# A change to a kernel

A Trainium2 kernel in raw Bass. Each change is traced through the code before it is run; then its result is given, and at the end why.

## The inputs

From the reference program:

~~~python
D_MODEL = 1024
BATCH = 1
SEQ = 256
DEPTH = 2
GRID_W = 64
CTX_LEN = 256
N_MIXERS = 2
N_A_LAYERS = (DEPTH + 1) // 2
N_B_LAYERS = DEPTH // 2
D_FF = 2816
N_MOD = 9
EPS = 1e-6
ROPE_BASE = 10000.0
Q_BLOCK = 128
NEG_INF = -1e30
A_HEADS = 8
A_HEAD_DIM = 64
A_V_DIM = 2 * A_HEAD_DIM
A_QKV_COLS = 3 * A_HEADS * A_V_DIM
A_WIDTH = A_HEADS * A_V_DIM
B_Q_HEADS = 16
B_KV_HEADS = 4
B_HEAD_DIM = 64
B_GROUP = B_Q_HEADS // B_KV_HEADS
B_QKV_COLS = (B_Q_HEADS + 2 * B_KV_HEADS) * B_HEAD_DIM
B_WIDTH = B_Q_HEADS * B_HEAD_DIM
WINDOW = 128
BAND_BLOCK = 128
N_BRANCH = 4
A_HEADS_2 = 4
A_HEAD_DIM_2 = 128
A_WIDTH_2 = A_HEADS_2 * A_HEAD_DIM_2
IDX_HEADS = 4
IDX_DIM = 64
TOPK_MAX = 256
CB_WIDTH = 512
CB_CONV = 31
CC_WIDTH = 512
CC_CONV = 3
SB_HEADS = 4
SB_HEAD_DIM = 128
SB_WIDTH = SB_HEADS * SB_HEAD_DIM
FFN_CONV = 3
ROPE_THETA = 500000.0
ROT_FRACTION_DIV = 4
BLOCK_Q = 128
NORM_EPS = 1e-6
N_IN = sum(SPLIT_SIZES)
_drawn_inputs = setup_inputs
def setup_inputs(seed=0):
    out = dict(first_inputs(seed))
    for name, value in second_inputs(seed + 1).items():
        if name != "x":
            out[name + "_2"] = value
    return out
def setup_inputs(seed=0):
    import zlib
    import numpy as np
    out = dict(_drawn_inputs(seed))
    spreads = {}
    factors = {'b_q_gain': 6.836,
     'b_k_gain': 6.495,
     'b_sink': 8.0,
     'g_qa_2': 7.305,
     'g_ka_2': 6.951,
     'g_kidx_2': 3.006,
     'cb_conv_b_2': 2.858,
     'cb_ln_b_2': 5.791}
    for name, (base, spread) in spreads.items():
        noise = np.random.default_rng([zlib.crc32(name.encode()), seed]).standard_normal(out[name].shape)
        drawn = base * np.exp(spread * noise) if base else spread * noise
        out[name] = __import__('jax').numpy.asarray(drawn.astype(out[name].dtype))
    for name, factor in factors.items():
        out[name] = (out[name] * factor).astype(out[name].dtype)
    return out
~~~

## The kernel

This version passes the check below. Parts that the changes do not touch are left out, as marked.

~~~python
import math
from collections import Counter
import numpy as np
import concourse.bass as bass
from concourse import mybir
from concourse.alu_op_type import AluOpType as ALU
F32 = mybir.dt.float32
F32R = mybir.dt.float32r
I32 = mybir.dt.int32
ACT = mybir.ActivationFunctionType
AX = mybir.AxisListType.X
P = 128
D = 1024
KC = D // P
SEQ = 256
CTX = 256
BOTH = SEQ + CTX
# ... lines 18 to 21 left out
HALF = FC // 2
# ... lines 23 to 28 left out
B_KV_HEADS = 4
B_GROUP = B_Q_HEADS // B_KV_HEADS
HD = 64
# ... lines 32 to 40 left out
RAWS = 4
# ... lines 42 to 47 left out
for _name, _w in (("aq", 512), ("ak", 512), ("av", 512), ("iq", 256), ("ik", 64), ("iw", 4), ("glu", 1024),
                  ("cc", 1536), ("sb", 1536), ("gate", 4096)):
# ... lines 50 to 54 left out
def _vec(name, width):
    global _at
    VEC[name] = (_at, width)
    _at += width
_vec("cond", KC * 2)
for _l in range(DEPTH):
# ... lines 61 to 83 stand in the diff
        o, w = CON[name]
        c[:, o:o + w] = np.asarray(a, np.float32).reshape(P, w)
    lane = np.arange(P)
# ... lines 87 to 103 stand in the diff
    t = np.arange(SEQ)
    row, col = (t // GRID_W).astype(np.float32), (t % GRID_W).astype(np.float32)
    ang = np.zeros((HD, SEQ), np.float32)
    for d in range(HD):
# ... lines 108 to 114 stand in the diff
    put("band", band)
    causal = np.zeros((P, 2, SEQ), np.float32)
    for q in range(2):
        causal[:, q, :] = np.where(t[None, :] <= q * P + lane[:, None], 0.0, LOWEST)
    put("causal", causal)
    put("fold", lane[:, None] % 32 == np.arange(2)[None, :])
    for name, dim in (("freq128", P), ("freq64", HD)):
        rot = dim // 4
        half = rot // 2
# ... lines 124 to 130 stand in the diff
    return c
class Run:
    def __init__(self, name, n, kc, cols, src, by, dmas=1, first=0):
        self.name, self.n, self.kc, self.cols, self.src, self.by = name, n, kc, cols, src, by
        self.dmas, self.first = dmas, first
class Unit:
    def __init__(self, run, j):
        self.run, self.j, self.at = run, j, run.first + j
        self.t0 = run.t0 + j
        self.slot = self.t0 % RING
        self.low = self.t0 % RAWS
        self.count = self.t0 + 1
        self.out = run.f0 + j + 1
def build(nc, x_t, vecs, consts, positions, cond_rows, ada_first, ada_t, pre_wi, pre_wo, post_wi, post_wo, a_w_qkv, a_w_o, b_w_qkv, b_w_o,
# ... lines 145 to 155 left out
    unit_done, hi_ready, lo_ready = (nc.alloc_semaphore(n) for n in ("unit_done", "hi_ready", "lo_ready"))
    stages, counts = [], {}
    units, psum_users, program, ada_units, chunks = [], [], [], [], []
    class Stage:
        def __init__(self, kind, run=None, N=SEQ, h=None, name=None, l=None, gate=None, gain=None, waits=(), x=None, ready=None,
                     after=None, mod=None, layer=None, which=None, wi=None, wo=None, dim=None, dest=None, ch0=0, rot=None, cos=None,
                     sin=None, tiles=None, items=(), scale=None, v=None, out=None, per=None,
                     pair=None, i=None, filler=None, steps=(), conv=None, next=None, early=0, runs=(), beside=(), late=(), pos=0, ahead=None):
            self.late, self.behind, self.angles, self.taps = late, None, None, None
            self.pos, self.select, self.centre, self.late_from = pos, None, None, None
            self.tail = stages[-1] if stages and stages[-1].kind == "heads" else None
            self.opens = stages[-1] if stages and stages[-1].kind == "norm" else None
            self.deferred, self.raw, self.again = None, False, None
            self.leads = None
            self.beside, self.ahead, self.follows, self.begun = beside, ahead, None, 0
            self.kind, self.run, self.N, self.h, self.name, self.l, self.x = kind, run, N, h, name, l, x
            self.gate, self.gain, self.waits, self.ready, self.after, self.mod = gate, gain, waits, ready, after, mod
            self.layer, self.which, self.wi, self.wo, self.pair = layer, which, wi, wo, pair
            self.dim, self.dest, self.ch0, self.rot, self.cos, self.sin = dim, dest, ch0, rot, cos, sin
            self.tiles, self.items, self.scale, self.v, self.i = tiles, items, scale, v, i
            self.out, self.per, self.filler, self.runs, self.steps, self.conv, self.next, self.early = out, per, filler, runs, steps, conv, next, early
            self.b = Counter(counts)
            if kind != "mods":
                stages.append(self)
        def takes(self, **events):
            for name, n in events.items():
                counts[name] = counts.get(name, 0) + n
            return self
    def add(run, filler=()):
        run.t0 = len(units)
        units.extend((run, j) for j in range(run.n))
        run.free = "psum_read_" + run.by
        run.f0 = counts.get(run.free, 0)
        psum_users.extend((run.free, run.f0 + j + 1) for j in range(run.n))
        counts[run.free] = run.f0 + run.n
        for j in range(run.n):
            program.extend(("chunk", a.first + k) for a, k in share_of(filler, j, run.n))
            program.append(("unit", run.t0 + j))
        return run
# ... lines 195 to 198 left out
        run = Run("ada", len(which) * PER_MOD, ADA_K, ADA_COLS, ada_src, None)
        run.t0 = 0
        ada_units.extend((run, j) for j in range(run.n))
# ... lines 202 to 216 left out
        return s.takes(ada_done=run.n, ada_rows=2 * len(which), ada_turned=len(which), mods_summed=len(which),
                       mods_ready=sum(w in (1, 2, 4, 7, 8) for w in which))
    def mods(layer, which):
        s = Stage("mods", layer=layer, which=which)
        s.first = len(chunks)
        s.steps = [(w, c) for w in which for c in range(KC)]
        chunks.extend((layer, w * KC + c) for w, c in s.steps)
        return s.takes(dot_done=2 * len(s.steps), mods_kept=len(which), mods_ready=sum(w in (1, 2, 4, 7, 8) for w in which))
# ... lines 225 to 234 left out
        return s.takes(squares_ready=sums, square_added=sums, square_summed=len(s.parts), log_ready=len(s.parts),
                       rstd_ready=len(s.parts), lat_done=len(s.parts) - 1 and 2, lat_kept=len(s.parts) - 1 and 2)
    def norm(N, after, mod=None, gain=None, before="ffn_in", raw=False):
# ... lines 238 to 241 left out
        s.takes(h_lo=n, h_hi_act=n)
        s.takes(**({} if raw else dict(h_scaled=n)))
        if after is not None:
            after.next = s
        s.h = ("h_lo", s.b["h_lo"], s)
# ... lines 247 to 252 stand in the diff
        s.h = ("h_lo", s.b["h_lo"], s)
        norms.append(s.h)
        return s
    def ffn(N, wi, wo, gate, fills=((), (), (), ())):
        for half in range(2):
            filler = [mods(layer, which) for layer, which in fills[2 * half]]
            wi_run = add(Run("wi", HALF, KC, 2 * P, two_of(wi, half * HALF * P, wi, D_FF + half * HALF * P), "dve", 2), filler)
            first = Stage("ffn_in", N=N, run=wi_run, h=norms[-1], filler=filler).takes(silu_ready=HALF, act_hi=HALF, act_lo=HALF)
            filler = [mods(layer, which) for layer, which in fills[2 * half + 1]]
            wo_run = add(Run("wo", KC, HALF, P, cols_of(wo, 0, P, half * HALF, HALF), "dve"), filler)
            last = Stage("proj", run=wo_run, N=N, gate=gate, x="act", ready=("act_lo", first.b["act_lo"]), filler=filler)
# ... lines 264 to 275 stand in the diff
    def plan_layer0():
        first = statistics(BOTH, None)
        ada(range(0, 2)).first = first
        program.append(("begin", 0))
        norm(BOTH, None, mod=(0, 0))
# ... lines 281 to 289 stand in the diff
        s.takes(scores_ready=2 * NI, score_max=NI, neg_max=NI, probs_ready=2 * NI, prob_sums=NI,
                prob2_scaled=NI, attn_ready=NI, attn_turned=NI, turned_copied=NI, out_head=A_HEADS, out_kept=A_HEADS,
                lam_step=4, lam_exp=1, out_squares=A_HEADS, out_sums=A_HEADS, out_log=A_HEADS, out_rstd=A_HEADS, out_full=A_HEADS, out_hi=A_HEADS, out_ready=A_HEADS)
        run = add(Run("dwo", 4, KC, 2 * P, cols_of(a_w_o[0], 0, 2 * P), "dve"))
        x = Stage("proj", run=run, N=BOTH, gate=(0, 5), x="h", ready=("out_ready", s.b["out_ready"]))
        x.begun, s.before = KC - 1, x
        norm(BOTH, x, mod=(0, 2))
        return ffn(BOTH, post_wi[0], post_wo[0], (0, 8),
                   fills=([(0, range(8, 9)), (1, range(0, 1))], [(1, range(1, 2))], [(1, range(2, 5))], []))
    def plan_layer1(x):
        norm(BOTH, x, mod=(1, 0))
# ... lines 301 to 309 stand in the diff
        n = B_Q_HEADS // 2 * 2
        s.takes(s_tables=3, s_scores=n, s_max=n, s_neg=n, s_shift=n, s_probs=2 * n, s_sink=n, s_total=n,
                s_rcp=n, s_attn=2 * n, s_turned=2 * n, s_copied=2 * n, s_chunk=n // 2, s_hi=n // 2, s_out=n // 2)
        run = add(Run("gwo", 4, KC, 2 * P, cols_of(b_w_o[0], 0, 2 * P), "dve"))
        x = Stage("proj", run=run, N=SEQ, gate=(1, 5), x="h", ready=("s_out", s.b["s_out"]))
        norm(SEQ, x, mod=(1, 2))
        first = len(stages)
        x = ffn(SEQ, post_wi[1], post_wo[1], (1, 8))
        stages[first].angles = dict(step=counts.get("angle_step", 0), done=counts.get("angle_done", 0))
        counts.update(angle_step=4 * 8 + 3, angle_done=4)
        return x
    def plan_second(l, x):
# ... lines 322 to 328 left out
        g.takes(glu_sig=4, glu_kept=2, conv_pad=1, conv_first=2 * CB_TAPS, conv_steps=CB_TAPS, conv_steps_product=CB_TAPS - 1)
        g.conv = g
        c = Stage("cc", pair=add(Run("cc", 4, KC, 2 * P, two_of(w, OFF["cc"] + 512, w, OFF["cc"] + 1024), "dve", 2)),
                  run=add(Run("cb", 2, KC, 2 * P, cols_of(w, OFF["cc"], 2 * P), "act")), l=l, h=h)
# ... lines 333 to 346 stand in the diff
        sel = Stage("select", waits=[("head_done", k.b["head_done"] + 1)])
        sel.takes(iw_turned=1, iw_kept=1, idx_scores=nt, idx_relu=2 * nt, idx_sum=nt * HEADS2, top_steps=nt * 22, sel_mask=nt)
# ... lines 349 to 352 left out
        def gates_of(i, first=0, n=4):
            return add(Run("gate", n, KC, 2 * P, cols_of(w, OFF["gate"] + i * D + first * 2 * P, 2 * P), "act", first=first))
        def branch_of(i, wo, first=0, n=4):
# ... lines 356 to 364 left out
        a = Stage("soft", waits=[(gates.run.free, gates.run.f0 + 4)], beside=each_of(oc_gates))
        a.ahead = (gates.run.free, gates.run.f0 + 1 + max(j for j in range(4) if Unit(gates.run, j).slot == 0))
        a.takes(s_scores=HEADS2, s_masked=HEADS2, s_max=HEADS2, s_neg=HEADS2, s_probs=nt * HEADS2, s_rcp=HEADS2, s_attn=nt * HEADS2,
                s_turned=HEADS2, s_copied=HEADS2, s_chunk=HEADS2, s_hi=HEADS2, s_out=HEADS2)
# ... lines 369 to 372 left out
        t = Stage("stick", ahead=("s_masked", a.b["s_masked"] + HEADS2), waits=[(oc_gates.run.free, oc_gates.run.f0 + 4)],
# ... lines 374 to 376 left out
        oc = Stage("branch", run=whole_branch_of(w_oc), x="oc", pos=1, l=l, late=(oc_gates, od_gates),
                   waits=[("cc_out", c.b["cc_out"] + 4), (od_gates.run.free, od_gates.run.f0 + 2)]).takes(merged=4, late_gates=4, gated_half=2)
        ob_gates = Stage("gates", run=gates_of(1), i=1, pos=3, l=l, h=h, waits=[(oc.run.free, oc.run.f0 + 2)])
        od = Stage("branch", run=whole_branch_of(w_od), x="od", pos=2, l=l, waits=[("od_out", t.b["od_out"] + HEADS2)]).takes(merged=4, gated_half=2)
        oc.late_from, od.late_from = oc.b["late_gates"], oc.b["late_gates"] + 2
        n = Stage("layernorm", l=l, waits=[("od_out", t.b["od_out"] + HEADS2), ("conv_steps", g.b["conv_steps"] + CB_TAPS),
                                           ("conv_first", g.b["conv_first"] + 2 * CB_TAPS)])
        n.takes(ln_sum=1, ln_mean=1, ln_mid=4, ln_sq=4, ln_var=1, ln_log=1, ln_rstd=1, ln_out=4, ln_act=4, ln_hi=4, ob_out=4)
# ... lines 385 to 393 left out
        run = add(Run("merge", 4, KC, 2 * P, cols_of(w_merge[l], 0, 2 * P), "dve"))
        x = Stage("proj", run=run, N=SEQ, x="h", ready=("m_lo", m.b["m_lo"]))
        norm(SEQ, x, gain=f"g_ffn{l}", before="conv_in", raw=True)
        for half in range(2):
# ... lines 398 to 408 left out
    def place(name, shape, where=None, dt=F32):
        n = 1
        for d in shape:
            n *= d
        if where is None:
            where = at[0]
            at[0] += (n * 4 + 63) // 64 * 64
        t = nc.alloc_sbuf_tensor_at(name, [P, n], dt, offset=where)
        return t[:, :] if len(shape) == 1 else t[:, :].rearrange("p (a n) -> p a n", a=shape[0])
# ... lines 418 to 420 left out
    chunk_at = at[0]
# ... lines 422 to 425 left out
    h_hi, h_lo = place("h_hi", (KC, BOTH), dt=F32R), place("h_lo", (KC, BOTH), dt=F32R)
    vec_sb, con_sb = place("vec_sb", (N_VEC,)), place("con_sb", (N_CON,))
    mod_sb = [place(f"mod_sb{i}", (MODC, 2)) for i in range(DEPTH)]
# ... lines 429 to 435 stand in the diff
    ARENA = 48 * 1024
    def over(name, at_kb, shape, dt=F32):
        return place(name, shape, arena + int(at_kb * 1024), dt)
    act_hi, act_lo = over("act_hi", 0, (HALF, BOTH), F32R), over("act_lo", 22, (HALF, BOTH), F32R)
    qk, v_lat = over("qk", 0, (2 * KC, BOTH)), over("v_lat", 32, (4, D))
    gq, gk, gv = over("gq", 0, (KC, SEQ)), over("gk", 8, (2, BOTH)), over("gv", 16, (4, B_KV_HEADS * HD))
# ... lines 442 to 448 left out
    iq, ik, iw_sb = over("iq", 44.25, (2, SEQ)), over("ik", 46.25, (1, SEQ)), over("iw_sb", 47.25, (2, HEADS2))
# ... lines 450 to 457 left out
    def tmp(name, at_kb, shape, dt=F32):
        return place(name, shape, temp + int(at_kb * 1024), dt)
    sq, rstd, scaled = tmp("sq", 0, (4, BOTH)), tmp("rstd", 8, (BOTH,)), tmp("scaled", 10, (2, BOTH))
# ... lines 461 to 466 stand in the diff
    probs, attn, attn_t = tmp("probs", 0, (4, BOTH)), tmp("attn", 8, (2, BOTH)), tmp("attn_t", 12, (2, BOTH))
    prob2, logits = tmp("prob2", 16, (BOTH,)), tmp("logits", 4, (2, BOTH))
# ... lines 469 to 479 left out
    ang = tmp("ang", 14, (8, SEQ))
    at[0] += TEMP
    assert at[0] <= nc.sbuf_usable_end, (at[0], nc.sbuf_usable_end)
    ps = [nc.alloc_psum_tensor(f"ps{i}", [P, 2, 512], F32) for i in range(RING)]
# ... lines 484 to 489 left out
    def vec(name, c=None):
        o, w = VEC[name]
        return vec_sb[:, o:o + w] if c is None else vec_sb[:, o + c:o + c + 1]
# ... lines 493 to 495 left out
    def con(name):
        if name in ANGLES:
# ... lines 498 to 503 stand in the diff
    pos_landed = nc.alloc_semaphore("pos_landed")
    x_landed, vec_landed, early_landed, con_landed, out_stored, cond_cleared, cond_ready, cond_landed, cond_all_ready = (
        nc.alloc_semaphore(n) for n in ("x_landed", "vec_landed", "early_landed", "con_landed", "out_stored", "cond_cleared",
# ... lines 507 to 509 left out
    for kind, n in program:
# ... lines 511 to 521 left out
    for i, (kind, n) in enumerate(whole_loads):
# ... lines 523 to 527 left out
    def raw_of(kind, n):
        i = n if kind == "ada" else len(ada_units) + n
        return raw[i % RAWS], landed_sem[i % RAWS], landed[i]
# ... lines 531 to 533 left out
        run, j = units[t]
# ... lines 535 to 538 left out
    def values_of(name, k, cols):
        if name in VALUES:
            return VALUES[name][:, k, cols]
        at_col = SEQ + cols.start % SEQ
# ... lines 543 to 548 stand in the diff
        return tuple(t[:, chunk, 0:SEQ] for t in branch["oa"])
    def waits_of(eng, s):
        for name, count in s.waits:
            eng.wait_ge(S[name], count)
    block = nc.Block()
    with block:
        @block.sync
        def _(sp):
# ... lines 557 to 562 stand in the diff
                    if n >= 2:
                        sp.wait_ge(S["dot_done"], 2 * n - 2)
                    sp.dma_start(chunk_w[n % 2], ada_t[layer][at_f * P:(at_f + 1) * P, :]).then_inc(chunk_landed[n % 2], 16)
                    continue
                if kind == "unit" and n >= RAWS:
                    sp.wait_ge(unit_done, n - RAWS + 1)
                elif kind == "unit":
                    sp.wait_ge(S["ada_done"], len(ada_units) - RAWS + n + 1)
                elif n >= RAWS:
                    sp.wait_ge(S["ada_done"], n - RAWS + 1)
                if (kind, n) == ("unit", positions_at):
                    sp.wait_ge(S["dot_done"], 2 * len(chunks))
                    sp.dma_start(pos_i[:, 0, :], positions[:, :]).then_inc(pos_landed, 16)
                run, j = units[n] if kind == "unit" else ada_units[n]
                whole, landing, _ = raw_of(kind, n)
# ... lines 578 to 583 stand in the diff
            sp.wait_ge(S["psum_read_dve"], counts["psum_read_dve"])
            sp.dma_start(out.rearrange("(c p) n -> p c n", p=P), xs[:, :, 0:SEQ]).then_inc(out_stored, 16)
            sp.wait_ge(out_stored, 16)
        @block.tensor
        def _(pe):
# ... lines 589 to 603 left out
            def dense(u, N, x, ready=None, begun=0):
# ... lines 605 to 607 left out
                first = ready is not None and u.j == 0
                blocks = range(run.cols // P)
# ... lines 610 to 614 left out
            def part(u, x, tok, ready=None, between=None):
                blocks = range(u.run.cols // P)
# ... lines 617 to 624 left out
            def rounded_first(u, x, tok, between=None):
                blocks = range(u.run.cols // P)
# ... lines 627 to 640 left out
            def square_sums(st, p):
# ... lines 642 to 646 left out
                pe.matmul(pm[:, 0, tok], con("ones"), square_sum[:, tok], start=True, stop=True).then_inc(S["square_summed"], 1)
# ... lines 648 to 679 left out
            def opening(s, x):
                norm = s.opens
                name, count, _ = norm.h
# ... lines 683 to 686 left out
                if s.N == BOTH:
# ... lines 688 to 691 left out
                    part(u, x, PARTS[1], (name, count + KC)).then_inc(unit_done, 1)
                    part(v, x, PARTS[1]).then_inc(unit_done, 1)
                    return
                if norm.deferred is not None:
                    open_unit(u)
                    part(u, x, PARTS[0], (name, count)).then_inc(unit_done, 1)
# ... lines 698 to 700 left out
                if norm.raw:
                    part(u, x, PARTS[0], (name, count)).then_inc(unit_done, 1)
                    square_sums(norm.st, 0)
                    open_unit(v)
                    part(v, x, PARTS[0]).then_inc(unit_done, 1)
# ... lines 706 to 726 left out
            def ending(s, x):
                u, v = Unit(s.run, s.run.n - 2), Unit(s.run, s.run.n - 1)
                open_unit(u)
                apart(u, x, 0).then_inc(S["lat_done"], 1)
                open_unit(v)
                apart(v, x, 0).then_inc(S["lat_done"], 1)
                apart(u, x, 1, s.next.st).then_inc(unit_done, 1)
                apart(v, x, 1).then_inc(unit_done, 1)
            def apart(u, x, p, st=None):
# ... lines 736 to 764 left out
            def ada_step(s, k):
                kind, j, bank_i, before = s.steps[k]
# ... lines 767 to 797 left out
            def dense_run(s):
# ... lines 799 to 804 left out
                if s.again is not None:
# ... lines 806 to 808 left out
                    part(third, x, PARTS[0], ready).then_inc(unit_done, 1)
# ... lines 810 to 822 left out
            def shared_last(s, x, ready):
                two, last = (Unit(s.run, 0), Unit(s.run, 1)), s.run.kc - 1
# ... lines 825 to 833 left out
            def heads(s):
# ... lines 835 to 846 left out
            def head_products(s, i):
                run, N, b = s.run, s.N, s.b
                nm = run.cols // P
                two = 2 * ((b["head_done"] + i) % 2)
                if s.dim:
                    pe.wait_ge(S["head_squares"], b["head_squares"] + i + 1)
                    if s.opens is not None and i == 0:
                        pe.wait_ge(S["log_ready"], b["log_ready"])
                    if b["head_log"] + i:
                        pe.wait_ge(S["head_log"], b["head_log"] + i)
                    ones = con("blocks" if s.dim == HD else "ones")
# ... lines 858 to 870 stand in the diff
                    u = Unit(run, j)
                    followed = s.follows is not None and j == run.n - 1
# ... lines 873 to 900 left out
            def diff_scores(s, i):
# ... lines 902 to 905 left out
                for c in range(2):
                    half = slice(c * HD, (c + 1) * HD)
                    pe.matmul(ps[DIFF_SLOT[i % 2]][:, c, 0:keys.stop - keys.start], qk[half, h, qt * P:(qt + 1) * P],
                              qk[half, KC + h, keys], start=True, stop=True).then_inc(S["scores_ready"], 1)
            def diff(s):
                b = s.b
                def turn(i):
                    n = 4 if i % 4 < 2 else 2
                    pe.wait_ge(S["attn_ready"], b["attn_ready"] + i + 1)
                    if i:
                        pe.wait_ge(S["turned_copied"], b["turned_copied"] + i)
                    else:
                        pe.wait_ge(S[s.values.free], s.values.f0 + s.values.n)
                    for k in range(n):
                        last = pe.transpose(bank[2][:, k * P:(k + 1) * P], attn[:, i % 2, k * P:(k + 1) * P], con("ident"))
                    last.then_inc(S["attn_turned"], 1)
# ... lines 922 to 932 left out
                def head_out(i):
                    h, step = divmod(i - 6, 4)
                    if step == 0 and 0 <= h < A_HEADS:
                        pe.wait_ge(S["out_squares"], b["out_squares"] + h + 1)
                        pe.matmul(pm[:, h % 2, :], con("ones"), qk[:, KC + h, :], start=True, stop=True).then_inc(S["out_sums"], 1)
# ... lines 938 to 957 left out
            def soft(s):
# ... lines 959 to 968 left out
                def turn(i):
                    pe.wait_ge(S["s_attn"], b["s_attn"] + 2 * i + 2)
                    if i >= 2:
                        pe.wait_ge(S["s_copied"], b["s_copied"] + i - 1)
                    for k in range(2):
                        for q in range(2):
                            last = pe.transpose(bank[2 + i % 2][:, k * SEQ + q * P:k * SEQ + (q + 1) * P],
                                                attn[:, i % 2, q * SEQ + k * P:q * SEQ + (k + 1) * P], con("ident"))
                    last.then_inc(S["s_turned"], 1)
# ... lines 978 to 1016 left out
            def pairs(s):
                b = s.b
                n = B_Q_HEADS // 2 * 2
                def turn(i):
                    for side in range(2):
                        pe.wait_ge(S["s_attn"], b["s_attn"] + 2 * i + side + 1)
                        if i:
                            pe.wait_ge(S["s_copied"], b["s_copied"] + 2 * i + side - 1)
                        elif not side:
                            pe.wait_ge(S[s.values.free], s.values.f0 + s.values.n)
                        for k in range(4):
                            last = pe.transpose(ps[PAIR_TURNED][:, side, k * P:(k + 1) * P], attn[:, side, k * P:(k + 1) * P], con("ident"))
                        last.then_inc(S["s_turned"], 1)
# ... lines 1030 to 1092 left out
            def stick(s):
# ... lines 1094 to 1103 left out
                def sums(h):
# ... lines 1105 to 1111 left out
                    pe.matmul(o[:, SEQ:], con("suffix"), m[:, SEQ:], start=True, stop=True).then_inc(S["z_sums"], 1)
# ... lines 1113 to 1151 left out
            def branch_out(s):
                def weigh(u):
                    x, k4 = x_of(s), range(u.run.kc)
                    first = s.ready is not None and u.j == 0
# ... lines 1156 to 1171 left out
        def _(act):
            LOG_EXP = "natural_log_exp_and_others"
            def rsqrt(o, mean_square, log_signal, log_count, signal):
                nc.scalar.activation(o, mean_square, ACT.Ln, bias=con("eps")).then_inc(S[log_signal], 1)
# ... lines 1176 to 1266 left out
            def proj(s):
# ... lines 1268 to 1272 left out
                two = len(norm.parts) == 2
# ... lines 1274 to 1326 left out
            def heads(s):
                run, N, b = s.run, s.N, s.b
                nm = run.cols // P
                if s.name == "first":
                    nc.scalar.preload_act_table_set(LOG_EXP)
                for j in range(run.n):
# ... lines 1333 to 1338 left out
                    two = slice(2 * (g % 2), 2 * (g % 2) + nm)
# ... lines 1340 to 1354 left out
            def deviation(s, i):
                b, N, nm = s.b, s.N, s.run.cols // P
# ... lines 1357 to 1442 left out
            def soft(s):
                b = s.b
                nc.scalar.preload_act_table_set(LOG_EXP)
                def exponentials(i):
# ... lines 1447 to 1450 left out
                    for q in range(2):
                        cols = slice(q * SEQ, (q + 1) * SEQ)
# ... lines 1453 to 1485 left out
            def pairs(s):
# ... lines 1487 to 1530 left out
            def cc(s):
                b = s.b
                def first(u):
# ... lines 1534 to 1558 left out
            def stick(s):
                b = s.b
                def kept(h):
# ... lines 1562 to 1689 left out
            nc.scalar.activation(cond[:, :, 0:2], vec("cond").rearrange("p (c s) -> p c s", s=2), ACT.Silu).then_inc(cond_ready, 1)
# ... lines 1691 to 1695 left out
        def _(dve):
            def split(u):
# ... lines 1698 to 1701 left out
                whole, _, _ = raw_of("unit", u.t0)
# ... lines 1703 to 1718 left out
            def add_whole_branch(s, u):
                b, run = s.b, s.run
                dve.wait_ge(unit_done, u.count)
                for half in range(2):
                    two = slice(4 * u.j + 2 * half, 4 * u.j + 2 * half + 2)
# ... lines 1724 to 1732 left out
                    nc.vector.tensor_tensor(merged[:, two, :], merged[:, two, :], gated_t, ALU.add).then_inc(S["merged"], 1)
                    dve.wait_ge(S["merged"], b["merged"] + 2 * u.j + half + 1)
            def add_branch(s, u, products):
                b, run = s.b, s.run
                dve.wait_ge(unit_done, u.count)
                two = slice(2 * u.at, 2 * u.at + 2)
# ... lines 1739 to 1744 left out
                else:
                    nc.vector.tensor_tensor(merged[:, two, :], merged[:, two, :], gated_t, ALU.add).then_inc(S["merged"], 1)
# ... lines 1747 to 1757 left out
            def ada(s):
                dve.wait_ge(vec_landed, 16)
                for i, which in enumerate(s.which):
                    part = slice(which * KC, (which + 1) * KC)
# ... lines 1762 to 1769 left out
            def dots(s, k):
# ... lines 1771 to 1784 left out
                part = slice(which * KC, (which + 1) * KC)
# ... lines 1786 to 1845 left out
            def proj(s):
                run, norm = s.run, s.next
                per = run.cols // P
                if s.gate is not None:
                    if s.b["mods_kept"]:
                        dve.wait_ge(S["mods_kept"], s.b["mods_kept"] - sum(len(a.which) for a in s.filler or ()))
                    dve.wait_ge(S["mods_ready"], s.b["mods_ready"] - sum(w in (1, 2, 4, 7, 8) for a in s.filler or () for w in a.which))
# ... lines 1853 to 1879 left out
                two = norm is not None and len(norm.parts) == 2
# ... lines 1881 to 1943 left out
            def ffn_in(s):
                N, b, run = s.N, s.b, s.run
                def gated(u):
# ... lines 1947 to 1952 left out
                    nc.vector.tensor_tensor(sil[:, r, 0:N], sil[:, r, 0:N], ps[u.slot][:, 1, 0:N], ALU.mult).then_inc(S[run.free], 1)
# ... lines 1954 to 1961 left out
            def heads(s):
                run, b = s.run, s.b
                nm = run.cols // P
# ... lines 1965 to 1972 stand in the diff
                        rotated(plain_tail, plain_tail.run.n - 1)
                    split_ahead(Unit(run, i))
                    if s.opens is not None and s.opens.deferred is s:
                        contexts(s.opens, min(3 * i, KC + 2), min(3 * i + 3, KC + 2))
                    two = 2 * ((b["head_done"] + i) % 2)
                    dve.wait_ge(S["head_kept"], b["head_kept"] + i + 1)
# ... lines 1979 to 1985 stand in the diff
                    conv_taps(s, i)
                    if i:
                        turned(s, i - 1)
# ... lines 1989 to 1998 stand in the diff
                nm, u = run.cols // P, Unit(run, i)
                two = 2 * ((b["head_done"] + i) % 2)
                if s.dim:
                    dve.wait_ge(S["head_rstd"], b["head_rstd"] + i + 1)
# ... lines 2003 to 2006 left out
                nc.vector.tensor_tensor(o, o, rope_t[:, 0:nm, :], ALU.add).then_inc(S["head_summed"], 1)
                if not s.dim:
                    dve.wait_ge(S["head_summed"], b["head_summed"] + i + 1)
# ... lines 2010 to 2016 stand in the diff
            def lambdas(s):
                b = s.b
                lam = vec("lambda").rearrange("p (a d) -> p a d", a=4)
# ... lines 2020 to 2029 left out
            def diff(s):
# ... lines 2031 to 2057 left out
                def head_out(i):
                    h, step = divmod(i - 10, 4)
                    if step == 0 and 0 <= h < A_HEADS:
# ... lines 2061 to 2064 left out
                        nc.vector.tensor_copy(h_hi[:, h, :], qk[:, h, :]).then_inc(S["out_hi"], 1)
# ... lines 2066 to 2082 left out
            def angle_steps(j):
                turn = 2 * math.pi
# ... lines 2085 to 2110 left out
            def soft(s):
# ... lines 2112 to 2133 left out
                def normed(i):
# ... lines 2135 to 2138 left out
                    for q in range(2):
                        cols = slice(q * SEQ, (q + 1) * SEQ)
# ... lines 2141 to 2179 left out
            def pair_tables(s):
                nc.vector.tensor_copy(ident_r, con("ident")).then_inc(S["s_tables"], 1)
                nc.vector.tensor_copy(band_r, con("band")).then_inc(S["s_tables"], 1)
                nc.vector.tensor_scalar(less_sink, vec("sink"), -1.0, None, ALU.mult).then_inc(S["s_tables"], 1)
            def pairs(s):
# ... lines 2185 to 2239 left out
            def select(s):
# ... lines 2241 to 2261 left out
                turns = [0]
# ... lines 2263 to 2332 left out
            def conv_taps(s, i):
                    if s.taps is None:
                        return
                    conv, first, share, end = s.taps
# ... lines 2337 to 2384 left out
                def add(n):
                    add_branch(*s.beside[n], beside_bank[n % 2])
# ... lines 2387 to 2494 left out
        def _(pool):
# ... lines 2496 to 2574 left out
def lay_out(inputs):
    arr = {k: np.asarray(v) for k, v in inputs.items()}
    x_t = np.concatenate([arr["x"][0].T, arr["ctx"][0].T], axis=1)
    vecs = np.zeros((P, N_VEC), np.float32)
    def put(name, a):
        o, w = VEC[name]
        vecs[:, o:o + w] = np.ascontiguousarray(a).reshape(P, w)
    def lanes(a):
        return a.reshape(-1, P).T
# ... lines 2584 to 2591 stand in the diff
    lanes_of = (heads[:, None] * HD + np.arange(HD)[None, :]).reshape(-1)
    arr["b_w_qkv"] = np.concatenate([arr["b_w_qkv"][:, :, lanes_of], arr["b_w_qkv"][:, :, D:]], axis=2)
    arr["b_w_o"] = arr["b_w_o"][:, lanes_of, :]
    put("sink", np.broadcast_to(arr["b_sink"][0][heads].reshape(1, -1), (P, B_Q_HEADS)))
    for l in range(DEPTH):
        put(f"g_mix{l}", lanes(arr["g_mix_2"][l]))
        put(f"b_gate{l}", lanes(arr["b_gate_2"][l]))
# ... lines 2599 to 2604 stand in the diff
        put(f"ln_b{l}", lanes(arr["cb_ln_b_2"][l]))
        put(f"cc_w{l}", arr["cc_conv_w_2"][l].T.reshape(4, P, CC_TAPS).transpose(1, 0, 2))
        put(f"g_ffn{l}", lanes(arr["g_ffn_2"][l]))
# ... lines 2608 to 2626 left out
~~~

## The check

Each version is built for the chip and then run in the instruction-level simulator with its race detector on. The run must end, and the outputs must be finite and agree with the reference within bounds. A version can fail by a data race, a semaphore race, a deadlock, NaN or inf, wrong values, a read of memory that it has not written, or a refusal by the build. The simulator fills memory that was never written with NaN and refuses most reads of bytes that still belong to an earlier tile. The race detector takes semaphore waits and drains, with what follows from them, as order. Queue order serves between TensorE's matmuls and transposes, except in the row-tile case below; on another engine it does not order a compute instruction's write after an earlier compute instruction's read, whatever the distance. It also counts as data races, when nothing orders them, two engines on one PSUM bank and 32-partition quadrant, reads included; two matmuls from different row tiles of one tiling mode into one bank and quadrant; and two Pool instructions in which different Q7 cores both read or both write the same 16 partitions, the cores being counted from each operand's start partition. A wait on an engine's compute instruction covers its earlier compute instructions. Most reads of SBUF or PSUM bytes last written under another tensor's name are refused, padding included.

## Change 1, to the kernel above

~~~diff
--- before.py
+++ after.py
@@ -61,23 +61,41 @@
     _vec(f"ada_b{_l}", MODC)
 for _name in ("a_q_gain", "a_k_gain", "a_subln", "b_q_gain", "b_k_gain"):
     _vec(_name, 1)
+for _name in ("a_q_gain", "a_k_gain", "b_q_gain", "b_k_gain"):
+    _vec(_name + "_swapped", 1)
 _vec("lambda", 4 * HD)
 _vec("sink", B_Q_HEADS)
 for _l in range(DEPTH):
     for _name, _w in (("g_mix", KC), ("b_gate", 4 * KC), ("g_qa", 1), ("g_ka", 1), ("g_kidx", 1),
+                      ("g_qa_swapped", 1), ("g_ka_swapped", 1), ("g_kidx_swapped", 1),
                       ("cb_w", 4 * CB_TAPS), ("cb_b", 4), ("ln_g", 4), ("ln_b", 4), ("cc_w", 4 * CC_TAPS),
                       ("g_ffn", KC), ("ffn_w", FC * CC_TAPS)):
         _vec(f"{_name}{_l}", _w)
 N_VEC = _at
 CON = {}
 _at = 0
-for _name, _w in (("ones", P), ("fold", 2), ("eps", 1), ("ident", P), ("blocks", P), ("rot_axial", P), ("rot_part128", P), ("rot_part64", P),
-                  ("suffix", P), ("cos_axial", SEQ), ("sin_axial", SEQ), ("band", 2 * SEQ),
+for _name, _w in (("ones", P), ("fold", 2), ("eps", 1), ("ident", P), ("blocks", P), ("suffix", P), ("cos_axial", SEQ), ("sin_axial", SEQ), ("band", 2 * SEQ),
                   ("causal", 2 * SEQ), ("freq128", 1), ("freq64", 1)):
     CON[_name] = (_at, _w)
     _at += _w
 N_CON = _at
 EARLY_CON = CON["ident"][0]
+def swaps_of(half, group):
+    pairs = []
+    for g in range(0, P, group[0]):
+        for b in range(g, g + group[1], 2 * half):
+            pairs.extend(((b, b + half, half), (b + half, b, half)))
+        if group[1] < group[0]:
+            pairs.append((g + group[1], g + group[1], group[0] - group[1]))
+    return pairs
+SWAPS = dict(rot_axial=swaps_of(HD // 4, (HD, HD)), rot_part128=swaps_of(P // 8, (P, P // 4)),
+             rot_part64=swaps_of(HD // 8, (HD, HD // 4)))
+def swapped(a, rot):
+    a = np.asarray(a).reshape(P)
+    out = np.zeros_like(a)
+    for to, of, n in SWAPS[rot]:
+        out[to:to + n] = a[of:of + n]
+    return out
 def shape_constants():
     c = np.zeros((P, N_CON), np.float32)
     def put(name, a):
@@ -87,17 +105,6 @@
     put("ident", np.eye(P))
     put("ones", np.ones((P, P)))
     put("blocks", (lane[:, None] // HD) == (lane[None, :] // HD))
-    def rotation(half, group):
-        r = np.zeros((P, P), np.float32)
-        for g in range(0, P, group[0]):
-            for b in range(0, group[1], 2 * half):
-                for f in range(half):
-                    r[g + b + half + f, g + b + f] = -1.0
-                    r[g + b + f, g + b + half + f] = 1.0
-        return r
-    put("rot_axial", rotation(HD // 4, (HD, HD)))
-    put("rot_part128", rotation(P // 8, (P, P // 4)))
-    put("rot_part64", rotation(HD // 8, (HD, HD // 4)))
     put("suffix", lane[:, None] >= lane[None, :])
     nf = HD // 4
     inv = (np.float32(10000.0) ** (-np.arange(nf, dtype=np.float32) / np.float32(nf))).astype(np.float32)
@@ -108,7 +115,8 @@
         ang[d] = (row if d // (HD // 2) == 0 else col) * inv[d % nf]
     ang = np.concatenate([ang, ang])
     put("cos_axial", np.cos(ang))
-    put("sin_axial", np.sin(ang))
+    sign = np.where(lane % (HD // 2) < HD // 4, -1.0, 1.0).astype(np.float32)
+    put("sin_axial", np.sin(ang) * sign[:, None])
     band = np.zeros((P, 2, SEQ), np.float32)
     for q in range(2):
         band[:, q, :] = np.where(np.abs(t[None, :] - (q * P + lane[:, None])) <= WINDOW, 0.0, NEG)
@@ -124,7 +132,7 @@
         f = (np.float32(500000.0) ** (-(np.arange(half, dtype=np.float32) * np.float32(2.0)) / np.float32(rot)))
         v = np.zeros(P, np.float32)
         for g in range(0, P, dim):
-            v[g:g + half] = f
+            v[g:g + half] = -f
             v[g + half:g + rot] = f
         put(name, v)
     put("eps", np.full(P, EPS))
@@ -247,6 +255,7 @@
         norms.append(s.h)
         return s
     norms = []
+    turns, turns_landed = {}, [0, 0]
     def normed_again(raw):
         s = Stage("again", N=SEQ, gain=raw.gain).takes(h_lo=KC, h_hi_act=KC, h_scaled=KC)
         s.parts, raw.again = raw.parts, s
@@ -264,12 +273,17 @@
         return last
     def head_units(run, N, dim, dest, ch0, rot, cos, sin, gain, name=None):
         shared = stages[-1] if stages[-1].kind == "norm" else None
-        u = Stage("heads", i=sum(a.kind == "heads" for a in stages), run=add(run), name=name, N=N, dim=dim, dest=dest, ch0=ch0, rot=rot, cos=cos, sin=sin, gain=gain, h=norms[-1])
+        gains = tuple(f"{gain[0]}{part}{gain[1]}" for part in ("", "_swapped")) if gain else None
+        u = Stage("heads", run=add(run), name=name, N=N, dim=dim, dest=dest, ch0=ch0, rot=rot, cos=cos, sin=sin, gain=gains, h=norms[-1])
+        for j in range(run.n):
+            parity = (u.b["head_done"] + j) % 2
+            turns_landed[parity] += 16 * len(SWAPS[rot])
+            turns[run.t0 + j] = (u, j, turns_landed[parity])
         if shared is not None and N < shared.N:
             shared.deferred = u
         n = run.n
-        u.takes(head_tables=1 if gain else 0, head_kept=n, head_squares=n if dim else 0, head_sums=n if dim else 0,
-                head_log=n if dim else 0, head_rstd=n if dim else 0, head_rotated=n, head_cos=n, head_summed=n, head_done=n)
+        u.takes(head_kept=n, head_squares=n if dim else 0, head_sums=n if dim else 0,
+                head_log=n if dim else 0, head_rstd=n if dim else 0, head_cos=n, head_summed=n, head_done=n)
         return u
     def value_units(run, tiles, dest):
         return Stage("values", run=add(run), tiles=tiles, dest=dest, h=norms[-1])
@@ -281,9 +295,9 @@
         x = ffn(BOTH, pre_wi[0], pre_wo[0], (0, 2), fills=([(0, range(2, 4))], [(0, range(4, 5))], [(0, range(5, 8))], []))
         norm(BOTH, x, mod=(0, 1), before="heads")
         head_units(Run("dq", 4, KC, 2 * P, cols_of(a_w_qkv[0], 0, 2 * P), "dve"), BOTH, HD, "qk", 0, "rot_axial",
-                   "cos_axial", "sin_axial", "a_q_gain")
+                   "cos_axial", "sin_axial", ("a_q_gain", ""))
         dk = head_units(Run("dk", 4, KC, 2 * P, cols_of(a_w_qkv[0], D, 2 * P), "dve"), BOTH, HD, "qk", KC, "rot_axial",
-                        "cos_axial", "sin_axial", "a_k_gain")
+                        "cos_axial", "sin_axial", ("a_k_gain", ""))
         dv = value_units(Run("dv", 4, KC, 2 * P, cols_of(a_w_qkv[0], 2 * D, 2 * P), "act"), 4, "v")
         s = Stage("diff", waits=[("head_done", dk.b["head_done"] + 4)])
         s.values, dv.follows = dv.run, s
@@ -301,9 +315,9 @@
         x = ffn(BOTH, pre_wi[1], pre_wo[1], (1, 2), fills=([(1, range(5, 7))], [], [(1, range(7, 9))], []))
         norm(BOTH, x, mod=(1, 1), before="heads")
         head_units(Run("gq", 4, KC, 2 * P, cols_of(b_w_qkv[0], 0, 2 * P), "dve"), SEQ, HD, "gq", 0, "rot_axial",
-                   "cos_axial", "sin_axial", "b_q_gain")
+                   "cos_axial", "sin_axial", ("b_q_gain", ""))
         k = head_units(Run("gk", 1, KC, 2 * P, cols_of(b_w_qkv[0], D, 2 * P), "dve"), BOTH, HD, "gk", 0, "rot_axial",
-                       "cos_axial", "sin_axial", "b_k_gain")
+                       "cos_axial", "sin_axial", ("b_k_gain", ""))
         v = value_units(Run("gv", 1, KC, 2 * P, cols_of(b_w_qkv[0], D + B_KV_HEADS * HD, 2 * P), "act"), 4, "gv")
         s = Stage("pairs", waits=[("head_done", k.b["head_done"] + 1)])
         s.values, v.leads = v.run, s
@@ -333,14 +347,14 @@
         c.conv = g
         c.takes(cc_gate=4, cc_pad=1, cc_steps=CC_TAPS, cc_steps_product=CC_TAPS - 1, cc_full=4, cc_hi=4, cc_out=4)
         q_heads = head_units(Run("aq", 2, KC, 2 * P, cols_of(w, OFF["aq"], 2 * P), "dve"), SEQ, P, "aq", 0, "rot_part128", "cos128",
-                   "sin128", f"g_qa{l}", "first")
+                   "sin128", ("g_qa", l), "first")
         head_units(Run("ak", 2, KC, 2 * P, cols_of(w, OFF["ak"], 2 * P), "dve"), SEQ, P, "ak", 0, "rot_part128", "cos128",
-                   "sin128", f"g_ka{l}")
+                   "sin128", ("g_ka", l))
         head_units(Run("iq", 1, KC, 2 * P, cols_of(w, OFF["iq"], 2 * P), "dve"), SEQ, None, "iq", 0, "rot_part64", "cos64",
                    "sin64", None)
         k = head_units(Run("ik", 1, KC, P, lambda j: [
             (col, w.rearrange("(k p) m -> p k m", p=P)[:, :, OFF["ik"]:OFF["ik"] + HD]) for col in (0, HD)], "dve", 2), SEQ, HD,
-            "ik", 0, "rot_part64", "cos64", "sin64", f"g_kidx{l}")
+            "ik", 0, "rot_part64", "cos64", "sin64", ("g_kidx", l))
         iw_run = add(Run("iw", 1, KC, HEADS2, cols_of(w, OFF["iw"], HEADS2), "act"))
         Stage("iw", run=iw_run, h=h)
         v = value_units(Run("av", 2, KC, 2 * P, cols_of(w, OFF["av"], 2 * P), "act"), 2, "av")
@@ -429,7 +443,6 @@
     cond = place("cond", (KC, 32))
     stats = place("stats", (64,))
     pos_i = place("pos_i", (1, SEQ), chunk_at, I32)
-    rot_gain = place("rot_gain", (2, P))
     ident_r = place("ident_r", (P,), chunk_at + SEQ * 4, F32R)
     band_r = place("band_r", (2 * SEQ,), chunk_at + SEQ * 4 + P * 4, F32R)
     arena = at[0]
@@ -461,6 +474,7 @@
     sil = tmp("sil", 0, (RING, BOTH))
     square_sum = scaled[:, 0, :]
     kept, hr, rope_t = tmp("kept", 8, (4, BOTH)), tmp("hr", 16, (2, BOTH)), tmp("rope_t", 20, (2, SEQ))
+    turned_qk, turned_gk = place("turned_qk", (4, SEQ), chunk_at), over("turned_gk", 20, (4, SEQ))
     rows = tmp("rows", 18, (D,))
     full = tmp("full", 14, (RING, BOTH))
     dot_t = [tmp(f"dot_t{i}", 14 + 4 * i, (D,)) for i in range(2)]
@@ -498,6 +512,7 @@
             return angles[:, ANGLES.index(name), :]
         o, w = CON[name]
         return con_sb[:, o:o + w]
+    turn_landed = [nc.alloc_semaphore(f"turn_landed{i}") for i in range(2)]
     landed_sem = [nc.alloc_semaphore(f"raw_landed{i}") for i in range(RAWS)]
     chunk_landed = [nc.alloc_semaphore(f"chunk_landed{i}") for i in range(2)]
     S = {name: nc.alloc_semaphore(name) for name in counts}
@@ -543,6 +558,10 @@
         return xs[:, XS_VALUES[name] + 2 * k + cols.start // SEQ, at_col:at_col + cols.stop - cols.start]
     def x_of(s):
         return dict(h=(h_hi, h_lo), raw=(raw_hi, raw_lo), act=(act_hi, act_lo), **branch)[s.x or "h"]
+    def turned_of(s, i):
+        two, nm = 2 * ((s.b["head_done"] + i) % 2), s.run.cols // P
+        apart = dict(qk=turned_qk, gq=turned_gk, gk=turned_gk)
+        return apart[s.dest][:, two:two + nm, :] if s.dest in apart else kept[:, two:two + nm, SEQ:BOTH]
     def dest_of(s, ch):
         return BUF[s.dest][:, s.ch0 + ch, :]
     def oa_of(chunk):
@@ -557,6 +576,16 @@
             sp.dma_start(vec_sb, vecs[:, :]).then_inc(vec_landed, 16)
             sp.dma_start(con_sb[:, 0:EARLY_CON], consts[:, 0:EARLY_CON]).then_inc(early_landed, 16)
             sp.dma_start(xs, x_t.rearrange("(c p) n -> p c n", p=P)).then_inc(x_landed, 16)
+            def turn(t):
+                s, j, _ = turns[t]
+                g = s.b["head_done"] + j
+                two, nm = 2 * (g % 2), s.run.cols // P
+                if g >= 2:
+                    sp.wait_ge(S["head_done"], g - 1)
+                sp.wait_ge(S["head_kept"], s.b["head_kept"] + j + 1)
+                o = turned_of(s, j)
+                for to, of, n in SWAPS[s.rot]:
+                    sp.dma_start(o[to:to + n], kept[of:of + n, two:two + nm, 0:SEQ]).then_inc(turn_landed[g % 2], 16)
             for kind, n in loads:
                 if kind == "chunk":
                     layer, at_f = chunks[n]
@@ -578,6 +607,8 @@
                 dst = whole[:, 0:run.kc * run.cols].rearrange("p (k m) -> p k m", k=run.kc)
                 for c0, src in run.src(j):
                     sp.dma_start(dst[:, :, c0:c0 + src.shape[2]], src).then_inc(landing, 16)
+                if kind == "unit" and n - RAWS in turns:
+                    turn(n - RAWS)
                 if (kind, n) == ("unit", 2):
                     sp.dma_start(con_sb[:, EARLY_CON:], consts[:, EARLY_CON:]).then_inc(con_landed, 16)
                     sp.dma_start(cond_all, cond_rows.rearrange("p (s k) -> p s k", s=2)).then_inc(cond_landed, 16)
@@ -858,13 +889,6 @@
                     for m in range(nm):
                         last = pe.matmul(pm[:, m, 0:N], ones, sq[:, two + m, 0:N], start=True, stop=True)
                     last.then_inc(S["head_sums"], 1)
-                if s.gain and not i:
-                    pe.wait_ge(S["head_tables"], b["head_tables"] + 1)
-                pe.wait_ge(S["head_kept"], b["head_kept"] + i + 1)
-                for m in range(nm):
-                    last = pe.matmul(ps[Unit(run, i).slot][:, 0, m * SEQ:(m + 1) * SEQ], rot_gain[:, s.i % 2, :] if s.gain else con(s.rot),
-                                     kept[:, two + m, 0:SEQ], start=True, stop=True)
-                last.then_inc(S["head_rotated"], 1)
             def values(s):
                 run = s.run
                 for j in range(run.n):
@@ -1965,8 +1989,6 @@
                 dve.wait_ge(con_landed, 16)
                 if s.cos in ANGLES:
                     dve.wait_ge(S["angle_done"], 4)
-                if s.gain:
-                    nc.vector.tensor_scalar(rot_gain[:, s.i % 2, :], con(s.rot), vec(s.gain), None, ALU.mult).then_inc(S["head_tables"], 1)
                 for i in range(run.n):
                     plain_tail = s.tail if not i and s.tail and not s.tail.dim else None
                     if plain_tail:
@@ -1979,7 +2001,7 @@
                     for m in range(nm):
                         o, x = dest_of(s, i * nm + m)[:, 0:SEQ], kept[:, two + m, 0:SEQ]
                         if s.gain:
-                            last = nc.vector.scalar_tensor_tensor(o, x, vec(s.gain), con(s.cos), ALU.mult, ALU.mult)
+                            last = nc.vector.scalar_tensor_tensor(o, x, vec(s.gain[0]), con(s.cos), ALU.mult, ALU.mult)
                         else:
                             last = nc.vector.tensor_tensor(o, x, con(s.cos), ALU.mult)
                     last.then_inc(S["head_cos"], 1)
@@ -1989,10 +2011,14 @@
                     elif s.tail:
                         turned(s.tail, s.tail.run.n - 1)
             def rotated(s, i):
-                u = Unit(s.run, i)
-                dve.wait_ge(S["head_rotated"], s.b["head_rotated"] + i + 1)
+                u, x = Unit(s.run, i), turned_of(s, i)
+                g = s.b["head_done"] + i
+                dve.wait_ge(turn_landed[g % 2], turns[u.t0][2])
                 for m in range(s.run.cols // P):
-                    last = nc.vector.tensor_tensor(rope_t[:, m, :], ps[u.slot][:, 0, m * SEQ:(m + 1) * SEQ], con(s.sin), ALU.mult)
+                    if s.gain:
+                        last = nc.vector.scalar_tensor_tensor(rope_t[:, m, :], x[:, m, :], vec(s.gain[1]), con(s.sin), ALU.mult, ALU.mult)
+                    else:
+                        last = nc.vector.tensor_tensor(rope_t[:, m, :], x[:, m, :], con(s.sin), ALU.mult)
                 last.then_inc(S[s.run.free], 1)
             def turned(s, i):
                 run, N, b = s.run, s.N, s.b
@@ -2010,7 +2036,7 @@
                     dve.sem_inc(S["head_done"], 1)
                     return
                 for m in range(nm if N > SEQ else 0):
-                    nc.vector.scalar_tensor_tensor(dest_of(s, i * nm + m)[:, SEQ:N], kept[:, two + m, SEQ:N], vec(s.gain),
+                    nc.vector.scalar_tensor_tensor(dest_of(s, i * nm + m)[:, SEQ:N], kept[:, two + m, SEQ:N], vec(s.gain[0]),
                                                    hr[:, m, SEQ:N], ALU.mult, ALU.mult)
                 dve.wait_ge(S["head_summed"], b["head_summed"] + i + 1)
                 nc.vector.tensor_tensor(o, o, hr[:, 0:nm, 0:SEQ], ALU.mult).then_inc(S["head_done"], 1)
@@ -2584,8 +2610,9 @@
     put("cond", np.stack([lanes(arr["c"][0]), lanes(arr["c_ctx"])], axis=-1))
     for l in range(DEPTH):
         put(f"ada_b{l}", lanes(arr["ada_b"][l]))
-    for name, key in (("a_q_gain", "a_q_gain"), ("a_k_gain", "a_k_gain"), ("b_q_gain", "b_q_gain"), ("b_k_gain", "b_k_gain")):
-        put(name, np.tile(arr[key][0], 2))
+    for name in ("a_q_gain", "a_k_gain", "b_q_gain", "b_k_gain"):
+        put(name, np.tile(arr[name][0], 2))
+        put(name + "_swapped", swapped(np.tile(arr[name][0], 2), "rot_axial"))
     put("a_subln", arr["a_subln_gain"][0])
     put("lambda", np.broadcast_to(arr["a_lambda"][0].reshape(1, -1), (P, 4 * HD)))
     heads = np.arange(B_Q_HEADS).reshape(B_KV_HEADS // 2, 2, B_GROUP).transpose(0, 2, 1).reshape(-1)
@@ -2599,6 +2626,9 @@
         put(f"g_qa{l}", arr["g_qa_2"][l])
         put(f"g_ka{l}", arr["g_ka_2"][l])
         put(f"g_kidx{l}", np.tile(arr["g_kidx_2"][l], 2))
+        put(f"g_qa_swapped{l}", swapped(arr["g_qa_2"][l], "rot_part128"))
+        put(f"g_ka_swapped{l}", swapped(arr["g_ka_2"][l], "rot_part128"))
+        put(f"g_kidx_swapped{l}", swapped(np.tile(arr["g_kidx_2"][l], 2), "rot_part64"))
         put(f"cb_w{l}", arr["cb_conv_w_2"][l].T.reshape(4, P, CB_TAPS).transpose(1, 0, 2))
         put(f"cb_b{l}", lanes(arr["cb_conv_b_2"][l]))
         put(f"ln_g{l}", lanes(arr["cb_ln_g_2"][l]))
~~~

### Trace

1. Hunks in order.
   - VEC gains `_swapped` columns (10 floats in all). CON loses three P-wide rotation tables. `swaps_of`, `SWAPS` and `swapped` are new.
   - `rotation` goes. `sin_axial` and `freq*` take the sign.
   - `turns` and `turns_landed` are new. `head_units` loses `i`, `head_tables` and `head_rotated`. The gain becomes a pair at each call that has one.
   - `rot_gain` goes. `turned_qk` (chunk_at), `turned_gk` (arena 20 KB), `turn_landed[2]` and `turned_of` are new.
   - SP gains `turn(t)`, issued after the load of unit t+RAWS.
   - PE loses the rotation matmul and its two waits. DVE reads the swapped copy from SBUF. `lay_out` fills the new vectors.

2. Swap lists. Axial is `swaps_of(16, (64, 64))`: g=0 gives b=0 and 32, g=64 gives b=64 and 96, two copies of 16 lanes each, so 8 DMAs over 128 lanes. `rot_part128` is half 16, group (128, 32): (0,16,16), (16,0,16), (32,32,96), so 3. `rot_part64` is half 8, group (64, 16): three copies at g=0 and three at 64, the third being (g+16, g+16, 48), so 6. Every list covers all 128 partitions, so no lane of the swapped copy stays unwritten, even where the sine is zero.

3. Is the algebra kept? Old `r[g+b+half+f, g+b+f] = -1` gave out[b+f] = -x[b+half+f], and +x[b+f] in the upper half. The new value is swapped x times signed sine: `lane % 32 < 16` gives -1 on the first half, which matches. The old table scaled row k by gain[k], so the gain belongs to the source lane, which is `swapped(gain)`. The names resolve: `("g_qa", 0)` gives `g_qa0` and `g_qa_swapped0`; `("a_q_gain", "")` gives `a_q_gain_swapped`. All are declared and filled.

4. Run-time angles: `v[g:g + half] = -f`. Cosine is even and sine is odd, so the sign is right mathematically. Does the range reduction accept negative angles? `angle_steps` is left out apart from `turn = 2 * math.pi`; this stays unseen.

5. Semaphore totals. dq[0] is g=0: parity 0, 8 DMAs, target 128; dq[1]: parity 1, target 128; dq[2]: parity 0, target 256. Can dq[2]'s increments fill dq[0]'s wait? The Trainium skill's DMA page warns that DMAs sharing a semaphore can satisfy a wait early. Here turn g=2 waits `head_done >= 1`, which comes after DVE waited for 128. At each wait the target is everything issued on that parity, so only full completion meets it. The last dk, g=7, has target 512 on parity 1. No ambiguity.

6. Buffer reuse. Turn g writes the half chosen by g%2 after `head_done >= g-1`, so groups 0..g-2 are complete, including g-2's rope reads. It reads `kept` after `head_kept >= b + j + 1`, after the ACT writes. ACT's rewrite of `kept` at g+2 must follow the DMA's read: DMA to `turn_landed` to DVE to `head_done`. ACT's own wait is left out, but the former reader (PE) was likewise chained into `head_done` through DVE.

7. Deadlock? turn(t) comes after load t+4, whose wait is unit t done. DVE calls `turned(s, i-1)` in iteration i after `head_kept` of i, which needs unit t+1, whose raw data was loaded before t+4. turn g wants group g-2, finished in iteration g-1; that needs turn g-2, earlier on SP. For iq, `rotated(plain_tail, ...)` runs before ik's split and needs iq's turn after load iq+4 = av[1]; ik, iw and av[0] wait only on older units. Do chunk loads sit between? Units after dk are dv and dwo; after gk, gv and gwo. No filler lies within four units. The chain moves.

8. PSUM release. `rotated` still does `last.then_inc(S[s.run.free], 1)`, but no longer reads PSUM. ACT's read into `kept` is covered: `head_kept`, then SP, DMA, DVE. If ACT's squares also read PSUM, PE itself waits `head_squares` before the sums, and `turned` waits `head_rstd` first. iq has no squares. Slot reuse is still after the ACT reads.

9. Removed PE waits. `head_tables` brought DVE's `con_landed` to PE. Does PE still have it for `con("blocks")`? That matmul already stood before the removed wait, and `ident` and `suffix` arrive in the same DMA, so its ordering did not come from there. The removed `head_kept` wait guarded the rotation operand, which is gone.

10. `turned_qk` is 4 * 256 * 4 = 4096 bytes at `chunk_at`. Earlier chunk reads: the dots precede DVE's projection, on which dq's h rests, then PE, ACT and `head_kept`. Next writer: the post-FFN chunk loads. In program order they follow dwo[3], whose load waits for dv[3]. Can dv[3] finish before dk[3]'s copy is read? PSUM slots rotate over RING units, two banks each, with `pm` also resident, so dv[2] or earlier waits for dk[3]'s release, which is the rope instruction itself. If the left-out loop building `loads` hoists chunks, that is unseen. `pos_i` and `ident_r` come later.

11. `turned_gk` is arena 20 to 24 KB. gq ends at 8, gk at 12, gv at 16 + 4 = 20 KB. It overlaps act_hi and act_lo, last read by PE before gq's units and rewritten after the pairs. gq cannot use `kept`'s upper half because deferred contexts may use `rstd` at 8 KB and `scaled` at 10 KB; it is indeed sent apart.

12. In the second blocks N is SEQ, so `kept[:, :, SEQ:BOTH]` holds no context values. The copy writes it before DVE reads it, under the same name. Other temporaries there during these heads are in left-out lines.

13. Operands: DVE takes two SBUF inputs starting at partition 0, with a [P,1] scalar. The DMAs are SBUF to SBUF, F32 both sides, partitions in dim 0, shapes [n, nm, 256] both sides. Space: 40 bytes of vectors against 1.5 KB of tables and 1 KB of `rot_gain` freed.

14. Weighing: no printed line fails. The riskiest access is the DMA write into `turned_qk` over the chunk buffers, closed by the head chain before it and the PSUM release after it. Residual doubt lies in negative angles in `angle_steps` and in unseen temporaries. A pass is forecast.

Verdict before the run: it passes the check (chance of passing: 77 in 100).

### Result

The version passed the check. It also gave the right result on a Trainium2 chip.

## Why change 1 passed

A near version failed with a data race:

~~~text
RaceCondition: Single-core race (core 0)
WRITE(kept_108) without proper synchronization with prior op READ(scaled_106) which is PE instruction #6852, but this WRITE is only synchronized with PE instructions through #6843. The current op is SDMA packets on HWDGE queue of SP (qSPDynamicHW) engines 0,1,2,3,4,5,6,7,8,9,10,11,12,13,14,15 (#407 on engine 0).
Prior Instruction I-8986 :  PE Matmult wait:S[log_ready]>=8 out=[dt.float32@pm_set+256:[[1024, 128], [1, 256]]] in=[dt.float32@scaled_106_set+256:[[1024, 128], [1, 256]], dt.float32@con_sb_67_set:[[2053, 128], [1, 128]]] start_tensor_calc=True stop_tensor_calc=True tile_size=(128, 128) tile_position=(0, 0)  update:S[square_summed]++1
[cut]
~~~

From that version to this one:

~~~diff
--- before.py
+++ after.py
@@ -561,7 +561,6 @@
     def turned_of(s, i):
         two, nm = 2 * ((s.b["head_done"] + i) % 2), s.run.cols // P
-        if s.N == SEQ:
-            return kept[:, two:two + nm, SEQ:BOTH]
-        return dict(qk=turned_qk, gk=turned_gk)[s.dest][:, two:two + nm, :]
+        apart = dict(qk=turned_qk, gq=turned_gk, gk=turned_gk)
+        return apart[s.dest][:, two:two + nm, :] if s.dest in apart else kept[:, two:two + nm, SEQ:BOTH]
     def dest_of(s, ch):
         return BUF[s.dest][:, s.ch0 + ch, :]
~~~

The easiest place to break was `gq`, the one rotated projection that the printed lines show with `N` of `SEQ` under a norm over `BOTH`: `if shared is not None and N < shared.N` defers that norm's context half past the opening of `gq`.

`kept` starts at 8 KB with 2 KB a row, so `kept[:, 1, SEQ:BOTH]` is 11 to 12 KB. `scaled` starts at 10 KB and `square_sum = scaled[:, 0, :]`, so those bytes are the context half of `square_sum`.

The near version sent every stage with `s.N == SEQ` there. Its message names an SP DMA write of `kept` against PE's read of `scaled` from element 256 into `pm`, updating `square_summed`. This is likely the first `gq` unit, which takes rows 0 and 1. SP waited for `head_done` and `head_kept`; the message puts that order at PE #6843, short of the reader #6852.

The deciding line is `apart = dict(qk=turned_qk, gq=turned_gk, gk=turned_gk)`. `turned_gk` is arena 20 to 24 KB, above `gv`, which ends at 20 KB. The stages still on the upper half of `kept` (`aq`, `ak`, `iq`, `ik`) come in the second mixer, whose printed norm has `N` of `SEQ`; that no context half is pending there is likely, since its opening norm is left out.

The rule, that a DMA's write needs a semaphore path from another engine's earlier compute reads, comes from the check and the message.

The trace in hindsight. The forecast was right. Step 11 decided it: "gq cannot use `kept`'s upper half because deferred contexts may use `rstd` at 8 KB and `scaled` at 10 KB". The near run bears out the `scaled` half of that; the near version also wrote 9 to 10 KB, inside `rstd`, but the message as shown does not name it. Step 14 ranked `turned_qk` as the riskiest access instead.

Step 4 left the negative angles open, and step 12 left the other temporaries; the correct results settle the angles, and the clean race check settles the temporaries for the simulator. Steps 6 (ACT's wait), 8 (where `rotated` is called) and 10 (`RING`, `pm`, the order of `loads`) rested on left-out lines; the pass agrees with them.

To carry over. When a DMA is given scratch inside a shared temporary, compute its byte range against every alias and check that its waits cover the last reader, above all where part of a norm is deferred into the stage that writes.
